# A change to a kernel

A Trainium2 kernel in raw Bass. Each change is traced through the code before it is run; then its result is given, and at the end why.

## The inputs

From the reference program:

~~~python
D_MODEL = 1024
BATCH = 1
SEQ = 1024
DEPTH = 1
DEC_BATCH = 8
DEC_SEQ = 8
PAST_LEN = 8192
PAGE_SIZE = 128
D_MIX = D_MODEL
W_A = D_MIX // 2
W_B = D_MIX - W_A
H_A = 8
H_B = 8
HD_B = W_B // H_B
D_IN = 2 * W_A + 2 * W_B
D_FF = 4 * D_MODEL
CONV_A_WIDTH = 31
CONV_B_WIDTH = 4
RG_C = 8.0
EPS = 1e-6
kernel_name = "hymba_conformer_rglru_adaln_decoder_step"
_drawn_inputs = setup_inputs
def setup_inputs(seed: int = 0) -> dict:
    key = jax.random.key(seed)
    ks = jax.random.split(key, 40)
    f32 = jnp.float32
    def nrm(k, shape, scale):
        return jax.random.normal(k, shape, f32) * scale
    u = jax.random.uniform(ks[0], (DEPTH, W_B), f32, 0.9, 0.999)
    a_base = u ** (1.0 / RG_C)
    lru_lambda = jnp.log(a_base) - jnp.log1p(-a_base)
    return {
        "x_prompt": nrm(ks[1], (BATCH, SEQ, D_MODEL), 1.0),
        "x_sample": nrm(ks[2], (DEC_BATCH, DEC_SEQ, D_MODEL), 1.0),
        "c_prompt": nrm(ks[3], (BATCH, D_MODEL), 1.0),
        "c_sample": nrm(ks[4], (DEC_BATCH, D_MODEL), 1.0),
        "state_conv_a": nrm(ks[5], (DEPTH, DEC_BATCH, CONV_A_WIDTH - 1, W_A), 1.0),
        "state_conv_b": nrm(ks[6], (DEPTH, DEC_BATCH, CONV_B_WIDTH - 1, W_B), 1.0),
        "state_lru_h": nrm(ks[7], (DEPTH, DEC_BATCH, W_B), 0.5),
        "w_ada": nrm(ks[8], (DEPTH, D_MODEL, 6 * D_MODEL), D_MODEL ** -0.5),
        "b_ada": nrm(ks[9], (DEPTH, 6 * D_MODEL), 0.02),
        "g_mix": 1.0 + nrm(ks[10], (DEPTH, D_MODEL), 0.02),
        "w_in": nrm(ks[11], (DEPTH, D_MODEL, D_IN), D_MODEL ** -0.5),
        "b_in": nrm(ks[12], (DEPTH, D_IN), 0.02),
        "conv_a_w": nrm(ks[13], (DEPTH, CONV_A_WIDTH, W_A), CONV_A_WIDTH ** -0.5),
        "conv_a_b": nrm(ks[14], (DEPTH, W_A), 0.02),
        "ln_a_g": 1.0 + nrm(ks[15], (DEPTH, W_A), 0.02),
        "ln_a_b": nrm(ks[16], (DEPTH, W_A), 0.02),
        "conv_b_w": nrm(ks[17], (DEPTH, CONV_B_WIDTH, W_B), CONV_B_WIDTH ** -0.5),
        "conv_b_b": nrm(ks[18], (DEPTH, W_B), 0.02),
        "w_gate_a": nrm(ks[19], (DEPTH, H_B, HD_B, HD_B), HD_B ** -0.5),
        "b_gate_a": nrm(ks[20], (DEPTH, W_B), 0.02),
        "w_gate_x": nrm(ks[21], (DEPTH, H_B, HD_B, HD_B), HD_B ** -0.5),
        "b_gate_x": nrm(ks[22], (DEPTH, W_B), 0.02),
        "lru_lambda": lru_lambda,
        "w_out": nrm(ks[23], (DEPTH, D_MIX, D_MODEL), D_MIX ** -0.5),
        "g_ffn": 1.0 + nrm(ks[24], (DEPTH, D_MODEL), 0.02),
        "w_up": nrm(ks[25], (DEPTH, D_MODEL, D_FF), D_MODEL ** -0.5),
        "w_down": nrm(ks[26], (DEPTH, D_FF, D_MODEL), D_FF ** -0.5),
        "g_final": 1.0 + nrm(ks[27], (D_MODEL,), 0.02),
    }
def setup_inputs(seed=0):
    import zlib
    import numpy as np
    out = dict(_drawn_inputs(seed))
    spreads = {}
    factors = {'g_mix': 2.956,
     'conv_a_b': 8.0,
     'ln_a_g': 22.406,
     'ln_a_b': 23.601,
     'b_gate_a': 8.0,
     'b_gate_x': 8.0,
     'g_ffn': 3.649,
     'g_final': 9.787}
    for name, (base, spread) in spreads.items():
        noise = np.random.default_rng([zlib.crc32(name.encode()), seed]).standard_normal(out[name].shape)
        drawn = base * np.exp(spread * noise) if base else spread * noise
        out[name] = __import__('jax').numpy.asarray(drawn.astype(out[name].dtype))
    for name, factor in factors.items():
        out[name] = (out[name] * factor).astype(out[name].dtype)
    return out
~~~

## The kernel

This version passes the check below. Parts that the changes do not touch are left out, as marked.

~~~python
from contextlib import ExitStack
import concourse.bass as bass
from concourse import mybir
F32 = mybir.dt.float32
F32R = mybir.dt.float32r
ALU = mybir.AluOpType
ACT = mybir.ActivationFunctionType
AX = mybir.AxisListType
P = 128
D = 1024
KD = D // P
SEQ = 1024
NB, TB = 8, 8
SMP = NB * TB
TOK = SEQ + SMP
NT = SEQ // P + 1
WA = 512
J = WA // P
# ... lines 19 to 26 left out
HALF = SEQ // 2
# ... lines 28 to 40 left out
GW = 512
ADA0 = 4
ADA_G = 6 * D // GW
ADA_PLAIN = 2
ADA_S = 6
LATE = ADA_G - ADA0 - ADA_S
ROW_L = 4 * (ADA0 + ADA_S)
# ... lines 48 to 51 left out
def trunk(nc, x_prompt, x_sample, c_prompt, c_sample, state_conv_a, state_conv_b, state_lru_h,
# ... lines 53 to 56 left out
    with ctx:
        def sb(name, shape, dt=F32):
            return ctx.enter_context(nc.sbuf_tensor(name, shape, dt))
        def shared(*layouts):
            out = {}
            for n, layout in enumerate(layouts):
                scope = ExitStack()
                for name, shape, dt in layout:
                    out[name] = scope.enter_context(nc.sbuf_tensor(name, shape, dt))
                if n < len(layouts) - 1:
                    scope.close()
                else:
                    ctx.push(scope)
            return out
        def sem(name):
            return ctx.enter_context(nc.semaphore(name))
        ident = sb("ident", [P, P])
        mean_w = sb("mean_w", [P, P])
        par = sb("par", [P, N_PAR])
        caw = sb("caw", [P, KA * J])
        mod = sb("mod", [P, 48, 9])
        sc_m = sb("sc_m", [P, KD, 9])
        sc_f = sb("sc_f", [P, KD, 9])
        pick = sb("pick", [P, 9])
        c_sig_t = sb("c_sig_t", [P, KD, 9])
        c_t = sb("c_t", [P, KD, 9])
        h_end = sb("h_end", [P, J, 9])
        h0 = sb("h0", [P, NB, J])
        hb = sb("hb", [P, 2, J])
        k4 = sb("k4", [P, 2, J])
        sp = sb("sp", [P, 5, J])
        eps = sb("eps", [P, 1])
        ssq = sb("ssq", [P, 3, NT])
        h0_a = sb("h0_a", [P, NB])
        h_mid = sb("h_mid", [P, J])
        raw = sb("raw", [P, 2, D])
        tail_b = sb("tail_b", [P, J, NB * (KB - 1)])
        tail_bp = sb("tail_bp", [P, J, KB - 1])
# ... lines 95 to 101 stand in the diff
        rx = shared([("conv_a_below", [P, J, TOK], F32), ("smp_prod", [P, 2, SMP, KA], F32)],
                    [("conv_a", [P, J, TOK], F32), ("gel", [P, J, TOK], F32)],
                    [("x2", [P, NT, D], F32)])
        conv_a, smp_prod, gel, x2 = rx["conv_a"], rx["smp_prod"], rx["gel"], rx["x2"]
        rh = shared([("ada0", [P, ADA0, KD, GW], F32)],
                    [("tmp_a", [P, KD, TOK], F32), ("tmp_b", [P, KD, TOK], F32)],
                    [("act_hi", [P, KD, TOK], F32R), ("act_lo", [P, KD, TOK], F32R)])
        ada0, act_hi, act_lo = rh["ada0"], rh["act_hi"], rh["act_lo"]
        tmp_a, tmp_b = rh["tmp_a"], rh["tmp_b"]
        rw = shared([("ld_sa", [120, 2, WA], F32), ("ld_c", [9, 2, D], F32),
                     ("ld_par", [P, 3, P], F32), ("ld_sb", [NB * (KB - 1), WA], F32)],
                    [("lru", [P, J, TOK], F32), ("ga", [P, J, GA_W], F32), ("rec", [P, J, RB_W], F32),
                     ("sg", [P, TOK], F32), ("ada_rows", [P, GW], F32),
                     ("tail_p", [P, J, KA - 1], F32)],
                    [("above_h", [P, J, TOK], F32), ("ada_h", [P, J, GA_W], F32R), ("ada_l", [P, J, RB_W], F32R)],
                    [("aw_hi", [P, 2, D], F32R), ("aw_lo", [P, 2, D], F32R)],
                    [("wb_hi", [P, KD, D], F32R), ("wb_lo", [P, KD, D], F32R)])
        ld_sa, ld_c, ld_par, ld_sb = (rw[n] for n in ("ld_sa", "ld_c", "ld_par", "ld_sb"))
        lru, ga, rec, sg, wb_hi, wb_lo = (rw[n] for n in ("lru", "ga", "rec", "sg", "wb_hi", "wb_lo"))
        tail_p = rw["tail_p"]
        cb = ga[:, :, 0:TOK]
        ada_rows, aw_hi, aw_lo = rw["ada_rows"], rw["aw_hi"], rw["aw_lo"]
        ada_h, ada_l = rw["ada_h"][:, :, KA - 1:KA - 1 + D], rw["ada_l"][:, :, KB - 1:KB - 1 + D]
        rg = shared([("gt_p", [P, D], F32), ("gt_s", [SMP, D], F32)],
                    [("wg", [P, 2, J, P], F32), ("rstd", [P, TOK], F32)])
        wg, rstd, gt_p, gt_s = rg["wg"], rg["rstd"], rg["gt_p"], rg["gt_s"]
        rt = shared([("sq", [P, J, CH], F32)], [("relu", [P, 2, CH], F32), ("relu2", [P, 2, CH], F32)],
                    [("stage", [P, 4, WA], F32)], [("raw_ada", [P, 2, 2 * GW], F32)], [("xn", [P, 2, D], F32)])
        raw_ada = rt["raw_ada"]
        sq, relu, relu2, stage, xn = rt["sq"], rt["relu"], rt["relu2"], rt["stage"], rt["xn"]
        ps = ctx.enter_context(nc.psum_tensor("ps", [P, 8, 512], F32))
        c_in, par_in, sa_in, wg_in = (sem(n) for n in ("c_in", "par_in", "sa_in", "wg_in"))
        x_in = [sem(f"x_in{t}") for t in range(NT)]
        ada0_in = [[sem(f"ada0_in{g}_{h}") for h in range(2)] for g in range(ADA0)]
        raw_in = [sem("raw_in0"), sem("raw_in1")]
        gf_in, stored = sem("gf_in"), sem("stored")
# ... lines 138 to 143 stand in the diff
        act_ord, dve_ord = sem("act_ord"), sem("dve_ord")
        c_sig, c_silu, c_tr, c_cp = sem("c_sig"), sem("c_silu"), sem("c_tr"), sem("c_cp")
        par_tr, par_cp, sa_tr, sa_cp = sem("par_tr"), sem("par_cp"), sem("sa_tr"), sem("sa_cp")
        ada0_used, ada0_hi, ada0_lo, ada0_free = (sem(n) for n in ("ada0_used", "ada0_hi", "ada0_lo", "ada0_free"))
        ada_hi, ada_lo, ada_used = sem("ada_hi"), sem("ada_lo"), sem("ada_used")
        rows_out, ada_tr, ada_evac = sem("rows_out"), sem("ada_tr"), sem("ada_evac")
        c_zero = sem("c_zero")
        std_done, xn_done = sem("std_done"), sem("xn_done")
        tr_done, hf_d, hf_a = sem("tr_done"), sem("hf_d"), sem("hf_a")
        xt_done, mf_a, mf_d, mh_a, mh_d = (sem(n) for n in ("xt_done", "mf_a", "mf_d", "mh_a", "mh_d"))
        nhi_done, nlo_done = sem("nhi_done"), sem("nlo_done")
        nlo_even, nlo_odd = sem("nlo_even"), sem("nlo_odd")
        sc_done = sem("sc_done")
        hi_ready, lo_ready = sem("hi_ready"), sem("lo_ready")
        strip_a, strip_b = sem("strip_a"), sem("strip_b")
        evac_a, evac_b = sem("evac_a"), sem("evac_b")
        ga_ready, conva_tap, convb_tap = sem("ga_ready"), sem("conva_tap"), sem("convb_tap")
        smp_ready, smp_sum, smp_bias = sem("smp_ready"), sem("smp_sum"), sem("smp_bias")
        gated, tails = sem("gated"), sem("tails")
        st_tr, st_cp = sem("st_tr"), sem("st_cp")
        gate_a, gate_x = sem("gate_a"), sem("gate_x")
        a_done, th_done, q_done, m_done, h_done, yb_done = (
            sem(n) for n in ("a_done", "th_done", "q_done", "m_done", "h_done", "yb_done"))
        k_done = sem("k_done")
        mean_done, xc_done, sq_done, var_done, sd_done, xs_done, sig_done, ya_done = (
            sem(n) for n in ("mean_done", "xc_done", "sq_done", "var_done", "sd_done", "xs_done",
                             "sig_done", "ya_done"))
        yhi_done, ylo_done = sem("yhi_done"), sem("ylo_done")
        yah_done, yal_done, a2_done, hend_done = (sem(n) for n in ("yah_done", "yal_done", "a2_done", "hend_done"))
        gt_mm, gt_cp = sem("gt_mm"), sem("gt_cp")
        tile_done, rmw_done = sem("tile_done"), sem("rmw_done")
        up_done, up_evac, r2_done, ffhi_done, fflo_done = (
            sem(n) for n in ("up_done", "up_evac", "r2_done", "ffhi_done", "fflo_done"))
        fin_y = sem("fin_y")
        ga_s = ga[:, :, GA_P:GA_W].rearrange("p j (b s) -> p j b s", s=GA_S)
# ... lines 179 to 182 left out
        wada_v = w_ada[0].rearrange("(k p) n -> p k n", p=P)
# ... lines 184 to 196 left out
        def wait(eng, s, value):
            if not isinstance(value, int) or value > 0:
                eng.wait_ge(s, value)
# ... lines 200 to 208 left out
        def unit(u):
            q, k = u // KD, u % KD
            return k, slice(q * GW, (q + 1) * GW), 2 + u % 6
        xu = xn[:, :, :].rearrange("p s (h c) -> p (s h) c", c=GW)
# ... lines 213 to 215 left out
        def _(sp):
            def load_x(t):
                src = x_prompt[0, t * P:(t + 1) * P, :] if t < NT - 1 else xs_rows
                sp.dma_start(x2[0:rows[t], t, :], src).then_inc(x_in[t], 16)
            def load_piece(n_ge, slot, src, view):
                wait(sp, lo_ready, n_ge)
                dst = raw_k[:, slot, :, :] if view else raw[:, slot, :]
                sp.dma_start(dst, src).then_inc(raw_in[slot], 16)
            def load_ada(m, i):
                wait(sp, ada_lo, 4 * m + i - 1)
                sp.dma_start(raw_ada[:, i % 2, :].rearrange("p (k n) -> p k n", n=GW),
                             wada_v[:, 2 * i:2 * i + 2, bass.ds(m * GW + ADA0 * GW, GW)]).then_inc(ada_in[i % 2], 16)
            sp.wait_ge(c_in, 32)
            for g in range(ADA0):
                for h in range(2):
                    sp.dma_start(ada0[:, g, 4 * h:4 * h + 4, :],
                                 wada_v[:, 4 * h:4 * h + 4, g * GW:(g + 1) * GW]).then_inc(ada0_in[g][h], 16)
                if g == ADA0 - 1:
                    for s in range(2):
                        load_piece(0, s, win_v[:, :, s * WA:s * WA + P], True)
                for t in ((0,), (1, 2), (3,), (4, 5, 6, 7, 8))[g]:
                    load_x(t)
            sp.wait_ge(nlo_even, KD + 1)
            sp.wait_ge(nlo_odd, KD)
            for m in range(2 * J):
                if m < 2 * J - 1:
                    nxt, apart = ((m + 1) * P, WA) if m < J - 1 else (2 * WA + (m + 1 - J) * 2 * P, P)
                    for s in range(2):
                        load_piece(2 * m + s + 1, s, win_v[:, :, nxt + s * apart:nxt + s * apart + P], True)
                if 0 < m <= ADA_S:
                    load_ada(m - 1, 2)
                    load_ada(m - 1, 3)
                if m < ADA_S:
                    load_ada(m, 0)
# ... lines 250 to 257 stand in the diff
            load_out(1)
            sp.wait_ge(strip_a, 2 * J * NC)
            load_late(0, 0)
            load_late(0, 2)
            load_out(2)
            load_out(3)
            sp.wait_ge(strip_b, 2 * J * NC)
            load_late(0, 1)
            load_late(0, 3)
            load_out(4)
            load_late(1, 0)
            load_out(5)
            load_out(6)
            load_late(1, 2)
            load_out(7)
            load_late(1, 1)
            load_late(1, 3)
            for a in range(2, LATE):
                for i in LATE_ORDER:
                    load_late(a, i)
            half_rows = 4 * (KA - 1)
            sp.wait_ge(st_cp, 5)
            sp.dma_start(ca_prompt[0, 0], stage[0:KA - 1, 2, :]).then_inc(staged_out, 16)
            for h in range(2):
                sp.dma_start(ca_sample[0, 4 * h:4 * h + 4].rearrange("b s c -> (b s) c"),
                             stage[0:half_rows, h, :]).then_inc(staged_out, 16)
            sp.dma_start(cb_prompt[0, 0], stage[64:64 + KB - 1, 2, :]).then_inc(staged_out, 16)
            sp.dma_start(cb_sample[0].rearrange("b s c -> (b s) c"),
                         stage[32:32 + NB * (KB - 1), 2, :]).then_inc(staged_out, 16)
            sp.wait_ge(yah_done, 2)
            sp.wait_ge(yal_done, 2)
            for t in range(4):
                load_x(t)
            sp.wait_ge(yhi_done, 2 * J)
            sp.wait_ge(ylo_done, 2 * J)
# ... lines 293 to 309 left out
            with sp.Fori(0, NBLK - 1) as b:
                mlp(b, False)
            mlp(NBLK - 1, True)
            sp.wait_ge(hi_ready, W_MLP0 + 8 * NBLK)
            sp.wait_ge(lo_ready, W_MLP0 + 8 * NBLK)
            sp.dma_start(raw[:, 0, :], g_final.partition_broadcast(P)).then_inc(gf_in, 16)
            for t in range(NT):
                sp.wait_ge(fin_y, t + 1)
                dst = y_prompt[0, t * P:(t + 1) * P, :] if t < NT - 1 else ys_rows
                sp.dma_start(dst, x2[0:rows[t], t, :]).then_inc(stored, 16)
            sp.wait_ge(stored, 16 * NT)
        @block.gpsimd
        def _(pool):
            pool.memset(ident[:, :], 0.0).then_inc(pool_ord, 1)
            pool.wait_ge(pool_ord, 1)
            pool.affine_select(out=ident[:, :], in_=ident[:, :], compare_op=ALU.not_equal, fill=1.0,
                               base=0, pattern=[[-1, P]], channel_multiplier=1).then_inc(pool_set, 1)
            pool.memset(mean_w[:, :], 1.0 / WA).then_inc(pool_set, 1)
# ... lines 328 to 334 left out
            def strip_lo(n, slot, used, count):
                wait(pool, used, count)
# ... lines 337 to 356 left out
            def sample_taps(j, slot):
                pool.wait_ge(ga_ready, 2 * j + 3)
                wait(pool, smp_sum, j - 1)
# ... lines 360 to 363 left out
            def step(m):
                if m < 2 * J - 1:
                    strip_lo(2 * m + 2, 0, strip_a, NC * (m + 1))
                if 0 < m <= ADA_S:
# ... lines 368 to 371 left out
                if m < ADA_S:
# ... lines 373 to 375 left out
                if m < ADA_S:
# ... lines 377 to 410 left out
            for j in range(J):
# ... lines 412 to 415 left out
                wait(pool, q_done, j)
                pool.tensor_tensor(a2[:, :], a_t[j], a_t[j], ALU.mult).then_inc(a2_done, 1)
            pool.wait_ge(st_tr, 3)
            pool.wait_ge(ada_tr, ADA0 + ADA_S)
            pool.wait_ge(ada_evac, ADA0 + ADA_S)
# ... lines 421 to 452 left out
        def _(act):
# ... lines 454 to 479 left out
            act.activation(stk[:, :, 0:9], c_t[:, :, :], ACT.Copy).then_inc(c_cp, 1)
# ... lines 481 to 486 left out
            def modulate(n, t, scale, shift0, slot, lo_sem, free):
                hf = xn[:, slot, :].rearrange("p (k c) -> p k c", c=P)
                if t < NT - 1:
                    act.wait_ge(tr_done, n + 1)
                    wait(act, lo_sem, free)
# ... lines 492 to 498 left out
                act.activation(act_hi[:, :, t * P:t * P + rows[t]], hf[:, :, 0:rows[t]], ACT.Copy).then_inc(nhi_done, 1)
            def hi(n, slot, dst, loaded):
                act.wait_ge(raw_in[slot], loaded)
                act.activation(dst, raw[:, slot, :], ACT.Copy).then_inc(hi_ready, 1)
            def strip_hi(n, slot, used, count):
                wait(act, used, count)
                hi(n, slot, w_hi[:, slot, :], 16 * (n // 2 + 1))
            def group_rows(g, bank):
                act.activation(ada_rows[:, :], ps[:, bank, :], ACT.Copy).then_inc(rows_out, 1)
# ... lines 508 to 513 left out
            def ada_split(m, i):
                q, slot = 4 * m + i, i % 2
                wait_apart(act, ada_in[slot], 16 * (2 * m + i // 2 + 1))
                wait(act, ada_used, q - 1)
                act.activation(aw_hi[:, slot, :], raw_ada[:, slot, :],
                               ACT.Copy).then_inc(ada_hi, 1)
            def rows9(g):
                act.wait_ge(ada0_used, g + 1)
                act.activation(ada_rows[0:9, :], ps[0:9, 6 + g % 2, :], ACT.Copy).then_inc(rows_out, 1)
            def ada0_high(e):
                g, i = ADA_PLAIN + e // 4, e % 4
                act.wait_ge(ada0_in[g][i // 2], 16)
                wait(act, ada0_free, e - 3)
                act.activation(ada_h[:, e % 4, :], ada0[:, g, 2 * i:2 * i + 2, :].rearrange("p a b -> p (a b)"),
                               ACT.Copy).then_inc(ada0_hi, 1)
# ... lines 529 to 531 left out
            for g, w in ((0, w_gate_a), (1, w_gate_x)):
                for half in range(2):
                    at = slice(64 * half, 64 * half + 64)
                    act.dma_start(wg[at, g, :, at], w[0].rearrange("(j h) i o -> h i j o", h=2)[half]).then_inc(wg_in, 16)
            norm_x(0)
            act.wait_ge(par_cp, 1)
            own(act.activation(sp[:, 0, :], par[:, C_LAM:C_LAM + J], ACT.Abs))
            act.activation(sp[:, 1, :], sp[:, 0, :], ACT.Exp, scale=-1.0).then_inc(k_done, 1)
            act.wait_ge(k_done, 2)
            act.activation(sp[:, 3, :], sp[:, 2, :], ACT.Ln).then_inc(k_done, 1)
# ... lines 542 to 563 left out
            def unit_full(u):
                k, cols, bank = unit(u)
                act.wait_ge(xt_done, u + 1)
                wait(act, nlo_even, u // 2 - 1)
                act.activation(xu[:, u % 4, :], ps[:, bank, :], ACT.Identity, scale=sc_m[:, k, 0:1],
                               bias=mod[:, M_SHM + k, 0:1]).then_inc(mf_a, 1)
            def unit_high(u):
                k, cols, _ = unit(u)
                act.wait_ge(mf_d, u // 2 + 1)
                act.activation(act_hi[:, k, cols], xu[:, u % 4, :], ACT.Copy).then_inc(mh_a, 1)
# ... lines 574 to 583 left out
            act.activation(act_hi[:, :, SEQ:TOK], xs, ACT.Copy).then_inc(mh_a, 1)
# ... lines 585 to 604 left out
            def step(m, out_a, out_b):
                turned = ADA0 + m - 2
                if 2 <= m <= ADA_S + 1:
                    act.wait_ge(ada_used, 4 * (m - 1))
                    group_rows(turned, 6)
                for c in range(NC):
                    if c == (1 if m == 2 * J - 1 else 2) and 2 <= m <= ADA_S + 1:
# ... lines 612 to 614 left out
                if m < 2 * J - 1:
                    act.wait_ge(raw_in[0], 16 * (m + 2))
                    act.activation(w_hi[:, 0, :], raw[:, 0, :], ACT.Copy).then_inc(hi_ready, 1)
                if m <= ADA_S:
# ... lines 619 to 623 left out
                if m < 2 * J - 1:
                    act.wait_ge(raw_in[1], 16 * (m + 2))
                    act.activation(w_hi[:, 1, :], raw[:, 1, :], ACT.Copy).then_inc(hi_ready, 1)
                if m < ADA_S:
# ... lines 628 to 645 left out
            for s in range(2):
                act.wait_ge(raw_in[s], 32)
                act.activation(w_hi[:, s, :], raw[:, s, :], ACT.Copy).then_inc(hi_ready, 1)
# ... lines 649 to 702 left out
            w_out_hi(4)
            recurrence(2)
            act.wait_ge(q_done, 2)
            w_out_hi(5)
            recurrence(3)
            def span(h):
                return slice(0, HALF) if h == 0 else slice(HALF, TOK)
            def roots(h):
                for j in range(J):
                    act.wait_ge(q_done, j + 1)
                    act.activation(m_t[j][:, span(h)], m_t[j][:, span(h)], ACT.Sqrt).then_inc(m_done, 1)
            def yb_hi(h, j):
                act.wait_ge(yb_done, J * h + j + 1)
                if h == 1:
                    act.wait_ge(hend_done, j + 1)
                at = slice(h * HALF, (h + 1) * HALF)
                ins = act.activation(act_hi[:, J + j, at], gel[:, j, at], ACT.Copy)
                if h == 1:
                    ins = act.activation(stk[:, J + j, 0:SMP], gel[:, j, SEQ:TOK], ACT.Copy)
                ins.then_inc(yhi_done, 1)
            def ya(h):
                act.wait_ge(xs_done, NC)
                at = span(h)
                for i in range(J):
                    last = act.activation(conv_a[:, i, at], conv_a[:, i, at], ACT.Silu,
                                          scale=par[:, C_LNG + i:C_LNG + i + 1], bias=par[:, C_LNB + i:C_LNB + i + 1])
                last.then_inc(ya_done, 1)
                act.wait_ge(ya_done, h + 1)
                at = slice(h * HALF, (h + 1) * HALF)
                ins = act.activation(act_hi[:, 0:J, at], conv_a[:, :, at], ACT.Copy)
                if h == 1:
                    ins = act.activation(stk[:, 0:J, 0:SMP], conv_a[:, :, SEQ:TOK], ACT.Copy)
                ins.then_inc(yah_done, 1)
            roots(0)
# ... lines 737 to 742 stand in the diff
            ya(1)
            def gates_out(first, bank_p, bank_s):
                act.wait_ge(gt_mm, first + 1)
                act.activation(gt_p[:, :], ps[:, bank_p:bank_p + 2, :].rearrange("p a b -> p (a b)"), ACT.Copy).then_inc(gt_cp, 1)
                act.wait_ge(gt_mm, first + 2)
                act.wait_ge(xs_done, NC)
                act.activation(gt_s[:, :], ps[0:SMP, bank_s:bank_s + 2, :].rearrange("p a b -> p (a b)"), ACT.Copy).then_inc(gt_cp, 1)
            gates_out(0, 4, 2)
            for j in range(J):
                yb_hi(1, j)
            act.wait_ge(st_tr, 6)
            act.activation(h_st[:, :], ps[0:9, 6, :], ACT.Copy).then_inc(st_cp, 1)
            act.wait_ge(st_cp, 6)
            act.wait_ge(staged_out, 16 * 5)
            act.dma_start(h_prompt[0], h_st[0:1, :]).then_inc(staged_out, 16)
            act.dma_start(h_sample[0], h_st[1:9, :]).then_inc(staged_out, 16)
            act.wait_ge(sc_done, 2)
            for t in range(NT):
                n = NT + t
                if t == 3:
                    act.wait_ge(staged_out, 16 * 7)
                    strip_hi(W_MLP0, 0, strip_a, 0)
                    strip_hi(W_MLP0 + 1, 1, strip_b, 0)
                if t > 0:
                    modulate(t - 1, t - 1, sc_f, M_SHF, 1, nlo_done, t - 1)
                def free():
                    act.wait_ge(rmw_done, t + 1)
                    wait(act, tr_done, t)
                norm(n, t, x2, xn[:, 0, :], free)
            modulate(NT - 1, NT - 1, sc_f, M_SHF, 1, nlo_done, 0)
            def mlp(b, last):
                n = W_MLP0 + 2 + 8 * b
                half = W_MLP0 // 2 + 1 + 4 * b
                def down(i, at, slot):
                    hi(n, slot, wb_hi[:, i, :], 16 * (half + at // 2 + 1))
                def strip(at, slot, count):
                    wait(act, up_done, count)
                    hi(n, slot, w_hi[:, slot, :], 16 * (half + at // 2 + 1))
                def relu_sq(i):
                    for c in range(NC):
# ... lines 783 to 785 left out
                        wait(act, r2_done, 12 * b + q - 1)
# ... lines 787 to 821 left out
        def _(dve):
# ... lines 823 to 828 left out
            dve.tensor_tensor(c_t[:, :, :], ps[:, 0, 0:9 * KD].rearrange("p (k c) -> p k c", c=9), c_sig_t[:, :, :],
                              ALU.mult).then_inc(c_silu, 1)
            dve.wait_ge(pool_set, 1)
            dve.tensor_scalar(stk[:, :, :], ident[:, :].unsqueeze(1).broadcast_to([P, KD, P]), 0.0, None,
                              ALU.mult).then_inc(c_zero, 1)
            dve.tensor_tensor(pick[:, :], ident[:, 0:9], ident[:, C_LO:C_LO + 9], ALU.add).then_inc(c_zero, 1)
# ... lines 835 to 842 left out
            dve.tensor_tensor(stk[:, :, C_LO:C_LO + 9], c_t[:, :, :],
# ... lines 844 to 853 left out
            def modulate(n, t, scale, shift0, slot, free, lo_sem):
                hf = xn[:, slot, :].rearrange("p (k c) -> p k c", c=P)
                dve.wait_ge(tr_done, n + 1)
                wait(dve, nhi_done, free)
# ... lines 858 to 877 left out
                cols = slice(t * P, t * P + rows[t])
# ... lines 879 to 890 left out
            e_, u_, ln_, w_ = (sp[:, n, :] for n in (1, 2, 3, 4))
# ... lines 892 to 917 left out
            dve.wait_ge(ada_evac, ADA0)
            scales(sc_m, M_SCM, C_GMIX)
            dve.wait_ge(sc_done, 1)
            def unit_full(u):
                k, cols, bank = unit(u)
                dve.wait_ge(xt_done, u + 1)
                wait(dve, nlo_odd, u // 2 - 1)
# ... lines 925 to 1007 left out
            def square(c):
                t0, w = c * CH, CW[c]
                dve.wait_ge(xc_done, c + 1)
                dve.wait_ge(ada_used, 4 * ADA_S)
# ... lines 1012 to 1041 left out
            staged(0, stage[0:KA - 1, 2, :], KA - 1)
            gated_input(0)
            staged(1, stage[0:half_rows, 0, :], half_rows)
            gated_input(1)
            staged(2, stage[0:half_rows, 1, :], half_rows)
            gated_input(2)
            staged(3, stage[64:64 + KB - 1, 2, :], KB - 1)
            gated_input(3)
            staged(4, stage[32:32 + NB * (KB - 1), 2, :], NB * (KB - 1))
# ... lines 1051 to 1054 left out
            def recur(h, j):
                at = slice(0, HALF) if h == 0 else slice(HALF, TOK)
# ... lines 1057 to 1062 left out
                own(dve.scalar_tensor_tensor(out=g_t[j][:, at], in0=m_t[j][:, at], scalar=0.5, in1=g_t[j][:, at],
                                             op0=ALU.mult, op1=ALU.mult))
                if h == 1:
                    dve.scalar_tensor_tensor(out=g_t[j][:, HALF:HALF + 1], in0=a_t[j][:, HALF:HALF + 1],
                                             scalar=h_mid[:, j:j + 1], in1=g_t[j][:, HALF:HALF + 1],
                                             op0=ALU.mult, op1=ALU.add)
                    own(dve.tensor_tensor(firsts(g_t[j]), firsts(g_t[j]), h0_a[:, :], ALU.add))
                dve.tensor_tensor_scan(m_t[j][:, at], a_t[j][:, at], g_t[j][:, at], 0.0, ALU.mult,
                                       ALU.add).then_inc(h_done, 1)
                dve.wait_ge(h_done, J * h + j + 1)
                if h == 0:
                    dve.tensor_copy(h_mid[:, j:j + 1], m_t[j][:, HALF - 1:HALF])
                dve.tensor_tensor(gel[:, j, at], m_t[j][:, at], gel[:, j, at], ALU.mult).then_inc(yb_done, 1)
            def ya_lo(h):
                at = slice(h * HALF, (h + 1) * HALF)
                dve.wait_ge(yah_done, h + 1)
                ins = dve.tensor_tensor(act_lo[:, 0:J, at], conv_a[:, :, at], act_hi[:, 0:J, at].bitcast(F32), ALU.subtract)
                if h == 1:
                    ins = dve.tensor_tensor(stk[:, 0:J, SMP:P], conv_a[:, :, SEQ:TOK],
                                            stk[:, 0:J, 0:SMP].bitcast(F32), ALU.subtract)
                ins.then_inc(yal_done, 1)
            def yb_lo(h, j):
                at = slice(h * HALF, (h + 1) * HALF)
                dve.wait_ge(yhi_done, J * h + j + 1)
                ins = dve.tensor_tensor(act_lo[:, J + j, at], gel[:, j, at], act_hi[:, J + j, at].bitcast(F32),
                                        ALU.subtract)
                if h == 1:
                    ins = dve.tensor_tensor(stk[:, J + j, SMP:P], gel[:, j, SEQ:TOK], stk[:, J + j, 0:SMP].bitcast(F32),
                                            ALU.subtract)
                ins.then_inc(ylo_done, 1)
            for j in range(J):
                recur(0, j)
            ya_lo(0)
            for j in range(J):
                yb_lo(0, j)
            for j in range(J):
                recur(1, j)
# ... lines 1100 to 1106 stand in the diff
            dve.wait_ge(ada_evac, ADA0 + ADA_S)
            dve.wait_ge(late_mod, 1)
            scales(sc_f, M_SCF, C_GFFN)
            def add_tile(t, bank, first):
                src = ps[:, bank:bank + 2, :].rearrange("p a b -> p (a b)")
                if t < NT - 1:
                    dve.tensor_tensor(src, src, gt_p[:, :], ALU.mult).then_inc(gated, 1)
                    dve.wait_ge(gated, first + 1)
                    dve.tensor_tensor(x2[:, t, :], x2[:, t, :], src, ALU.add).then_inc(rmw_done, 1)
                else:
                    dve.tensor_tensor(src[0:SMP], src[0:SMP], gt_s[:, :], ALU.mult).then_inc(gated, 1)
                    dve.tensor_tensor(src[SMP:P], src[SMP:P], gt_s[:, :], ALU.mult).then_inc(gated, 1)
                    dve.wait_ge(gated, first + 2)
                    dve.tensor_tensor(x2[0:SMP, t, :], x2[0:SMP, t, :], src[0:SMP], ALU.add).then_inc(gated, 1)
                    dve.wait_ge(gated, first + 3)
                    dve.tensor_tensor(x2[0:SMP, t, :], x2[0:SMP, t, :], src[SMP:P], ALU.add).then_inc(rmw_done, 1)
            GATED = NT - 1 + 3
            dve.wait_ge(gt_cp, 2)
            dve.wait_ge(sc_done, 2)
            for t in range(NT):
                n = NT + t
                dve.wait_ge(x_in[t], 32)
                dve.wait_ge(tile_done, t + 1)
                add_tile(t, out_bank(t), t)
                if t > 0:
                    modulate(t - 1, t - 1, sc_f, M_SHF, 1, t - 1, nlo_done)
                wait(dve, tr_done, t)
                scale_rows(n, t, x2, xn[0:rows[t], 0, :])
            modulate(NT - 1, NT - 1, sc_f, M_SHF, 1, NT - 1, nlo_done)
            def squares(b):
                for q in range(12):
                    i, c = q // NC, q % NC
                    r, f = relu[:, q % 2, 0:CW[c]], relu2[:, q % 2, 0:CW[c]]
                    dve.wait_ge(up_evac, 12 * b + q + 1)
                    dve.tensor_tensor(f, r, r, ALU.mult).then_inc(r2_done, 1)
# ... lines 1142 to 1144 left out
                    cols = slice(c * CH, c * CH + n)
# ... lines 1146 to 1175 left out
        def _(pe):
            mm = nc.tensor.matmul
            pe.wait_ge(pool_set, 1)
            pe.wait_ge(c_in, 32)
            for k in range(KD):
                last = nc.tensor.transpose(ps[:, 0, 9 * k:9 * k + 9], ld_c[0:9, 0, k * P:(k + 1) * P], ident[0:9, 0:9])
            last.then_inc(c_tr, 1)
            def ada_plain(g):
                for h in range(2):
                    pe.wait_ge(ada0_in[g][h], 16)
                    for k in range(4 * h, 4 * h + 4):
                        last = mm(ps[0:9, 6 + g % 2, :], c_t[:, k, :], ada0[:, g, k, :], start=(k == 0), stop=(k == KD - 1))
                last.then_inc(ada0_used, 1)
            def ada(i, bank, wh, wl, used):
                for h in range(2):
                    c = stk[:, 2 * i + h, :]
                    mm(ps[:, bank, :], c, wh[:, h * GW:(h + 1) * GW], start=(i == 0 and h == 0), stop=False)
                    last = mm(ps[:, bank, :], c, wl[:, h * GW:(h + 1) * GW], start=False, stop=(i == 3 and h == 1))
                last.then_inc(used, 1)
            def group_turn(g, bank, col):
                pe.wait_ge(rows_out, g + 1)
                for i in range(4):
                    last = mm(ps[:, bank, col + 9 * i:col + 9 * i + 9], ada_rows[:, i * P:(i + 1) * P], pick[:, :],
                              start=True, stop=True)
                last.then_inc(ada_tr, 1)
            def turn(n, t, src):
# ... lines 1202 to 1206 left out
                for k in range(KD):
                    last = nc.tensor.transpose(ps[:, b + k // 4, (k % 4) * P:(k % 4) * P + r],
                                               src[0:r, k * P:(k + 1) * P], ident[0:r, 0:r])
                last.then_inc(tr_done, 1)
            def turn_unit(u):
# ... lines 1212 to 1214 left out
                for i in range(4):
# ... lines 1216 to 1218 left out
                    last = nc.tensor.transpose(ps[:, bank, i * P:(i + 1) * P], x2[:, t, k * P:(k + 1) * P], ident[:, :])
                last.then_inc(xt_done, 1)
            def turn_samples():
                pe.wait_ge(xn_done, NT)
                pe.wait_ge(mf_a, 6)
                for k in range(KD):
                    last = nc.tensor.transpose(ps[:, 6, k * SMP:(k + 1) * SMP], x2[0:SMP, NT - 1, k * P:(k + 1) * P],
                                               ident[0:SMP, 0:SMP])
                last.then_inc(xt_done, 1)
            def turn9(g):
                pe.wait_ge(rows_out, g + 1)
                for i in range(4):
                    at = P + 36 * g + 9 * i
                    last = mm(ps[:, 0, at:at + 9], ada_rows[0:9, i * P:(i + 1) * P], ident[0:9, 0:9], start=True, stop=True)
# ... lines 1233 to 1237 left out
            def group_turn0(g):
                pe.wait_ge(rows_out, g + 1)
                for i in range(4):
                    at = P + 36 * g + 9 * i
                    last = mm(ps[:, 0, at:at + 9], ada_rows[:, i * P:(i + 1) * P], pick[:, :], start=True, stop=True)
# ... lines 1243 to 1246 left out
            nc.tensor.transpose(ps[:, 1, 0:N_PAR], ld_par[0:N_PAR, 0, :], ident[0:N_PAR, 0:N_PAR])
            nc.tensor.transpose(ps[:, 1, P:P + KA * J], ld_par[0:KA * J, 1, :], ident[0:KA * J, 0:KA * J])
            nc.tensor.transpose(ps[:, 1, 256:288], ld_par[0:32, 2, :], ident[0:32, 0:32])
            for j in range(J):
                last = nc.tensor.transpose(ps[:, 1, 288 + 24 * j:312 + 24 * j], ld_sb[:, j * P:(j + 1) * P],
                                           ident[0:24, 0:24])
# ... lines 1253 to 1255 left out
            for h in range(2):
                for j in range(J):
                    last = nc.tensor.transpose(ps[:, 2 + h, 120 * j:120 * j + 120], ld_sa[:, h, j * P:(j + 1) * P],
                                               ident[0:120, 0:120])
# ... lines 1260 to 1276 left out
            def strip(slot, bank, c, done):
                for k in range(KD):
# ... lines 1279 to 1281 left out
                    mm(out, wh, xh, start=(k == 0), stop=False)
                    mm(out, wh, xl, start=False, stop=False)
                    last = mm(out, wl, xh, start=False, stop=(k == KD - 1))
                last.then_inc(done, 1)
            def mean(c, bank, src, done):
                for j in range(J):
                    last = mm(ps[:, bank, 0:CW[c]], mean_w[:, :], src(j), start=(j == 0), stop=(j == J - 1))
# ... lines 1289 to 1294 left out
            def var_a(c):
                pe.wait_ge(sq_done, c + 1)
                if c == 1:
                    pe.wait_ge(ada_evac, ADA0 + ADA_S)
# ... lines 1299 to 1301 left out
            def step(m, last=False):
                for s, done in ((0, strip_a), (1, strip_b)):
                    pe.wait_ge(hi_ready, 2 * m + s + 1)
                    pe.wait_ge(lo_ready, 2 * m + s + 1)
                    for c in range(NC):
                        out, count = ((evac_b, NC * m - 1), (evac_b, NC * m), (evac_a, NC * m + 1),
                                      (evac_a, NC * m + 2), (evac_a, NC * m + 3), (evac_b, NC * m + 1))[3 * s + c]
                        wait(pe, out, count)
                        strip(s, (s + c) % 2, c, done)
                        if isinstance(m, int) and s == 0 and c == 0 and 2 <= m <= ADA_S + 1:
                            group_turn(ADA0 + m - 2, 7, 0)
                        if isinstance(m, int) and c > 0 and m <= ADA_S:
# ... lines 1314 to 1327 left out
                    pe.wait_ge(nlo_odd, (4, 8, 8)[c])
                    for s, done in ((0, strip_a), (1, strip_b)):
                        if c == 0:
                            pe.wait_ge(hi_ready, s + 1)
                            pe.wait_ge(lo_ready, s + 1)
                        strip(s, 2 * c + s, c, done)
                        if c == 0 and s == 0:
                            turn_unit(14)
                            turn_unit(15)
                            turn_samples()
                pe.wait_ge(evac_a, NC)
            pe.wait_ge(par_cp, 4)
            pe.wait_ge(sa_cp, 2)
            pe.wait_ge(ada_evac, ADA0)
            first_step()
            for m in range(1, 2 * J - 1):
                step(m)
            step(2 * J - 1, True)
            pe.wait_ge(wg_in, 64)
            pe.wait_ge(xc_done, NC)
            def turn_state(n, bank, r, src):
                wait(pe, st_cp, n)
                for j in range(J):
                    last = nc.tensor.transpose(ps[0:r, bank, j * P:(j + 1) * P], src(j), ident[:, :])
                last.then_inc(st_tr, 1)
            def recurrent_gates(j):
                pe.wait_ge(convb_tap, 2 * KB * (j + 1))
                for g, done, out in ((0, gate_a, evac_a), (1, gate_x, evac_b)):
                    for c in range(NC):
                        if j > 0:
                            pe.wait_ge(out, NC * (2 * J + j) - 2 + c)
                        if j == 0 and 3 * g + c == 5:
                            pe.wait_ge(sd_done, 1)
                        mm(ps[:, 3 * g + c, 0:CW[c]], wg[:, g, j, :], cb[:, j, c * CH:c * CH + CW[c]],
                           start=True, stop=True).then_inc(done, 1)
# ... lines 1363 to 1373 stand in the diff
            pe.wait_ge(tails, 1)
            pe.wait_ge(sd_done, NC)
# ... lines 1376 to 1391 stand in the diff
                    g = mod[:, row0 + k, :]
                    last = mm(ps[:, bank_p + k // 4, (k % 4) * P:(k % 4 + 1) * P], g[:, 0:1].broadcast_to([P, P]),
                              ident[:, :], start=True, stop=True)
                last.then_inc(gt_mm, 1)
                for k in range(KD):
                    last = mm(ps[0:SMP, bank_s + k // 4, (k % 4) * P:(k % 4 + 1) * P],
                              gt_tok[:, int(row0 == M_GTF), k, :], ident[:, :],
                              start=True, stop=True)
                last.then_inc(gt_mm, 1)
            pe.wait_ge(evac_a, 3 * J * NC)
            pe.wait_ge(evac_b, 3 * J * NC)
# ... lines 1403 to 1408 stand in the diff
                        middle()
                    ready(k)
                    halves = [(ps[:, bank + h, :], wb_hi[:, k, h * 512:(h + 1) * 512],
                               wb_lo[:, slots[k], h * 512:(h + 1) * 512]) for h in range(2)]
                    end = k == n_k - 1
                    if t < NT - 1:
                        ah, al = act_k(k)
                        for out, wh, wl in halves:
                            mm(out, ah, wh, start=(k == 0), stop=False)
                            mm(out, ah, wl, start=False, stop=False)
                        for out, wh, wl in halves:
                            last = mm(out, al, wh, start=False, stop=end)
                    else:
                        for out, wh, wl in halves:
                            mm(out, stk[:, k, :], wh, start=(k == 0), stop=False)
                            last = mm(out, stk[:, k, :], wl, start=False, stop=end)
                last.then_inc(tile_done, 1)
            def w_out_ready(k):
                pe.wait_ge(hi_ready, W_OUT0 + k + 1)
                pe.wait_ge(lo_ready, W_OUT0 + k + 1)
            for t in range(NT):
                if t >= 3:
                    pe.wait_ge(rmw_done, 2 if t < 5 else t - 1)
                if t % 4 == 0 and t < NT - 1:
                    h = t // 4
                    pe.wait_ge(yhi_done, J * (h + 1))
                    pe.wait_ge(ylo_done, J * (h + 1))
                    pe.wait_ge(yah_done, h + 1)
                    pe.wait_ge(yal_done, h + 1)
                if t == 1:
                    pe.wait_ge(gt_cp, 2)
                tile_product(t, out_bank(t), KD,
                             lambda k: (act_hi[:, k, t * P:(t + 1) * P], act_lo[:, k, t * P:(t + 1) * P]),
                             w_out_ready if t == 0 else lambda k: None, LO_SLOT,
                             (lambda: turn(2, 2, xn[:, 0, :])) if t == 4 else None)
                if t == 1:
                    pe.wait_ge(hend_done, J)
                    for j in range(J):
                        last = nc.tensor.transpose(ps[0:9, 6, j * P:(j + 1) * P], h_end[:, j, :], ident[:, :])
# ... lines 1448 to 1456 left out
            def mlp(b, first):
                n = W_MLP0 + 8 * b
                for i in range(FI):
                    at = (0, 1, 4, 7)[i]
                    pe.wait_ge(hi_ready, n + at + 1)
                    pe.wait_ge(lo_ready, n + at + 1)
                    if i == 1:
                        pe.wait_ge(rmw_done, NT * b + NT - 1)
                    for c in range(NC):
# ... lines 1466 to 1472 left out
                        wait(pe, up_evac, 12 * b + 3 * i + c - 5)
# ... lines 1474 to 1502 left out
_OUTS = [(1, SEQ, D), (NB, TB, D), (1, 1, KA - 1, WA), (1, 1, KB - 1, WA), (1, 1, WA),
         (1, NB, KA - 1, WA), (1, NB, KB - 1, WA), (1, NB, WA)]
# ... lines 1505 to 1519 left out
~~~

## The check

Each version is built for the chip and then run in the instruction-level simulator with its race detector on. The run must end, and the outputs must be finite and agree with the reference within bounds. A version can fail by a data race, a semaphore race, a deadlock, NaN or inf, wrong values, a read of memory that it has not written, or a refusal by the build. The simulator fills memory that was never written with NaN and refuses most reads of bytes that still belong to an earlier tile.

## Change 1, to the kernel above

~~~diff
--- before.py
+++ after.py
@@ -95,7 +95,7 @@
         rr = shared([("tail_a", [P, J, NB * (KA - 1)], F32)],
                     [("gt_tok", [P, 2, KD, SMP], F32)])
         tail_a, gt_tok = rr["tail_a"], rr["gt_tok"]
-        rs = shared([("h_st", [9, WA], F32)], [("ada_late", [P, 4, KD, P], F32)],
+        rs = shared([("h_st", [9, WA], F32)], [("ada_late", [P, KD, GW], F32)],
                     [("w_hi", [P, 2, D], F32R), ("w_lo", [P, 2, D], F32R)])
         h_st, ada_late, w_hi, w_lo = (rs[n] for n in ("h_st", "ada_late", "w_hi", "w_lo"))
         stk = sb("stk", [P, KD, P], F32R)
@@ -138,6 +138,7 @@
         ada_in = [sem("ada_in0"), sem("ada_in1")]
         late_in = [sem(f"late_in{i}") for i in range(4)]
         late_used, late_mod = sem("late_used"), sem("late_mod")
+        late_rows, late_turn = sem("late_rows"), sem("late_turn")
         staged_out = sem("staged_out")
         pool_set = sem("pool_set")
         pool_ord = sem("pool_ord")
@@ -250,8 +251,8 @@
                     load_ada(m, 1)
             def load_late(a, i):
                 wait(sp, late_used, 4 * (a - 1) + (0, 2, 1, 3)[i] + 1)
-                at = (ADA0 + ADA_S + a) * GW + i * P
-                sp.dma_start(ada_late[:, i, :, :], wada_v[:, :, at:at + P]).then_inc(late_in[i], 16)
+                at, ks = (ADA0 + ADA_S + a) * GW, slice(2 * i, 2 * i + 2)
+                sp.dma_start(ada_late[:, ks, :], wada_v[:, ks, at:at + GW]).then_inc(late_in[i], 16)
             def load_out(k):
                 load_piece(W_OUT0 + k - 1, k % 2, w_out[0, k * P:(k + 1) * P, :], False)
             load_out(0)
@@ -737,6 +738,10 @@
             w_out_hi(6)
             w_out_hi(7)
             roots(1)
+            act.wait_ge(late_used, 4 * LATE)
+            for a in range(LATE):
+                at = slice(32 * a, 32 * a + 9)
+                act.activation(stage[at, 3, :], ps[at, 7, :], ACT.Copy).then_inc(late_rows, 1)
             ya(0)
             for j in range(J):
                 yb_hi(0, j)
@@ -1100,7 +1105,7 @@
             ya_lo(1)
             for j in range(J):
                 yb_lo(1, j)
-            dve.wait_ge(late_used, 4 * LATE)
+            dve.wait_ge(late_turn, LATE)
             b_late = par[:, C_BADA + ROW_L:C_BADA + 48].unsqueeze(2).broadcast_to([P, 48 - ROW_L, 9])
             dve.tensor_tensor(mod[:, ROW_L:48, :], ps[:, 7, 0:9 * (48 - ROW_L)].rearrange("p (r c) -> p r c", c=9),
                               b_late, ALU.add).then_inc(late_mod, 1)
@@ -1363,11 +1368,19 @@
             def late_piece(q):
                 a, i = q // 4, LATE_ORDER[q % 4]
                 pe.wait_ge(late_in[i], 16 * (a + 1))
-                at = 36 * a + 9 * i
-                for k in range(KD):
-                    last = mm(ps[:, 7, at:at + 9], ada_late[:, i, k, :], c_t[:, k, :],
+                for k in (2 * i, 2 * i + 1):
+                    last = mm(ps[32 * a:32 * a + 9, 7, :], c_t[:, k, :], ada_late[:, k, :],
                               start=(k == 0), stop=(k == KD - 1))
                 last.then_inc(late_used, 1)
+            def turn_late():
+                pe.wait_ge(late_rows, LATE)
+                for a in range(LATE):
+                    at = slice(32 * a, 32 * a + 9)
+                    wait(pe, late_turn, a)
+                    for i in range(4):
+                        last = mm(ps[:, 7, 36 * a + 9 * i:36 * a + 9 * i + 9], stage[at, 3, i * P:(i + 1) * P],
+                                  ident[at, at], start=True, stop=True)
+                    last.then_inc(late_turn, 1)
             pe.wait_ge(evac_a, 2 * J * NC)
             pe.wait_ge(evac_b, 2 * J * NC)
             recurrent_gates(0)
@@ -1376,16 +1389,19 @@
             turn_state(0, 6, KA - 1, lambda j: tail_p[:, j, :])
             recurrent_gates(1)
             late_piece(0)
+            late_piece(1)
             turn_state(1, 6, 4 * (KA - 1), lambda j: tail_a[:, j, 0:120])
             recurrent_gates(2)
-            late_piece(1)
+            late_piece(2)
+            late_piece(3)
             turn_state(2, 6, 4 * (KA - 1), lambda j: tail_a[:, j, 120:240])
             recurrent_gates(3)
             pe.wait_ge(tails, 2)
             turn_state(3, 6, KB - 1, lambda j: tail_bp[:, j, :])
-            late_piece(2)
+            late_piece(4)
+            late_piece(5)
             turn_state(4, 6, NB * (KB - 1), lambda j: tail_b[:, j, :])
-            for q in range(3, 4 * LATE):
+            for q in range(6, 4 * LATE):
                 late_piece(q)
             def gates(row0, bank_p, bank_s):
                 for k in range(KD):
@@ -1403,6 +1419,7 @@
             pe.wait_ge(st_cp, 5)
             pe.wait_ge(tails, 3)
             gates(M_GTM, 4, 2)
+            turn_late()
             def tile_product(t, bank, n_k, act_k, ready, slots, middle=None):
                 for k in range(n_k):
                     if middle is not None and k == n_k // 2:
~~~

### Trace

1. The hunks in order.
 - `ada_late` becomes `[P, KD, GW]` instead of `[P, 4, KD, P]`, in the memory shared with `h_st` and `w_hi`/`w_lo`.
 - Semaphores `late_rows` and `late_turn` are new.
 - `load_late` fetches k rows 2i and 2i+1 over 512 columns, instead of all k over 128.
 - ACT waits for `late_used` 8, then copies bank 7 rows 0..8 and 32..40 into `stage[..., 3, :]`.
 - DVE waits on `late_turn` instead of `late_used`.
 - `late_piece` puts `c_t` stationary and writes `ps[32a:32a+9, 7, :]`; `turn_late` turns `stage` rows into bank 7 columns 0..71.
 - Pieces 0..5 move earlier on PE, and `turn_late` follows `gates(M_GTM, 4, 2)`.

2. Sizes: `ADA_G` = 6·1024/512 = 12, so `LATE` = 12−4−6 = 2. `ada_late` is 8·512·4 = 16384 bytes per partition, as was 4·8·128·4. No space grows.

3. Does a load land on strip weights still in use? Piece i covers floats 1024i to 1024i+1023. `w_hi` slots 0 and 1 hold floats 0..2047, `w_lo` slots 0 and 1 hold 2048..4095. Pieces 0 and 2 are slot 0 of each and follow the `strip_a` wait; pieces 1 and 3 are slot 1 and follow `strip_b`. The old layout had the same float ranges, so each load overwrites only released strips.

4. Reuse for a = 1: waits are 4·0+(0,2,1,3)[i]+1, thus 1, 3, 2, 4 for i = 0..3. With issue order 0, 2, 1, 3, piece (0,i) completes at exactly that count. `LATE_ORDER` itself is left out, but SP's printed first loads and this tuple agree on 0, 2, 1, 3. `late_in[i]` goes 16 then 32, and the second DMA starts only after PE consumed the first, so no mixing of increments.

5. Accumulation: with that order k runs 0,1,4,5,2,3,6,7. `start` is on k = 0, first, and `stop` on k = 7, last. The group for a = 0 owns quadrant 0 of bank 7, and a = 1 quadrant 1. The Trainium skill (PSUM) says the first matmul clears the bank only over the quadrants written, so a = 1 starting does not disturb a = 0. The eight groups never interleave within a quadrant: q 0..3 precede 4..7.

6. Operands: `c_t[:, k, :]` is [128, 9], `ada_late[:, k, :]` [128, 512], output [9, 512], one full bank, as `ada_plain` does. Output partitions 0 and 32 are legal column tiles. `c_t` is written long before and was read here already.

7. Who holds bank 7 meanwhile? Printed users: `recurrent_gates` takes 0..5, `turn_state` 6, `gates` 2..5. `group_turn` used 7 earlier, and `sd_done` NC has been waited for before the first piece. ACT reads bank 7 after `late_used` 8; PE writes it again only after `late_rows` 2. DVE reads only after `late_turn` 2. No two engines meet there.

8. `turn_late`: the stationary operand is `stage[32a:32a+9, 3, i*P:(i+1)*P]`, moving `ident[at, at]`, a 9×9 identity on the same partitions. The output [128, 9] goes to 36a+9i = 9(4a+i), which DVE's view reads as row 4a+i, column c. Feature i·128+p of group a matches the old placement. Are a = 0 and a = 1 different row tiles in one bank, which the skill names as a collision? Yes, but `wait(pe, late_turn, a)` for a = 1 waits for 1, an increment on the completion of a = 0's last matmul. That closes it.

9. `stage` slot 3 is bytes 6144..8191, shared with `raw_ada` slot 1 and `xn` slot 1. `raw_ada` readers finish before PE's `ada` matmuls, and PE waits for `sd_done` NC. Both precede `late_used` 8. Later `xn` slot 1 is written by `modulate`, which waits for `tr_done` of a `turn` that PE issues after `turn_late`; matmuls complete in program order by the skill. `staged` uses slots 0..2 only. PE reads only rows that ACT wrote. So no stale or unwritten bytes.

10. Deadlock from earlier pieces? `late_piece(1)` needs only load (0,2), issued after `strip_a`. `late_piece(2)` needs load (0,1), behind `load_out(3)`, hence `lo_ready` W_OUT0+2: low parts of w_out pieces 0 and 1. PE now stands there before `turn_state(2)` and `recurrent_gates(3)`. Could those low parts need `turn_state(2)`, since pool waits for `st_tr` 3? That wait stands after pool's j loop, which includes `q_done` 3.

11. `q_done` 3 needs ACT's `recurrence(2)`, behind `w_out_hi(4)`, behind `load_out(4)`, behind low parts 0..2. Were these after pool's loop, the earlier version would already have locked. So they do not come after it; the exact lines are left out.

12. `late_piece(4)` needs low parts 0..2, and `late_piece(5)`, behind `load_out(6)`, parts 0..4. Only `turn_state(4)` and later is now held back. DVE has reached `gated_input(3)`, so `q_done` 4 is available for `roots(0)`. Part 4's lines are omitted; its hi precedes `recurrence(2)`, and no printed wait ties its lo to `st_tr` 5 or `st_cp` 5. Pieces 6 and 7 follow `load_out(7)` and need parts 0..5; `w_out_hi(7)`, before ACT's new wait, needs that load too.

13. ACT at `late_used` 8: PE's remaining pieces do not need `ya`, by step 12. PE at `late_rows` 2 has already issued the gates that `gates_out` needs, so ACT proceeds. DVE at `late_turn` 2 sits after `yb_lo(1, j)`; nothing in `turn_late` waits on DVE after that. The chain ends.

14. `h_st` overlaps `ada_late` k = 0; its ACT write needs `st_tr` 6, after PE's pieces. Removing DVE's direct `late_used` wait loses nothing: `late_turn` implies it.

15. Forecast: no certain fault. The riskiest new access is the pair of row tiles into bank 7, closed by `wait(pe, late_turn, a)`; the residual doubt is the unseen low-part schedule behind `late_piece(5)`. The version should run clean and give equal values.

Verdict before the run: it passes the check (chance of passing: 80 in 100).

### Result

The version passed the check. It also gave the right result on a Trainium2 chip.

## Why change 1 passed

A near version failed with a data race:

~~~text
PsumBankConflict: PSUM bank conflict (core 0): PE WRITE(ps) and the earlier PE WRITE(ps) both use PSUM bank 7, partitions 0-31, and nothing orders them: the earlier instruction is PE instruction #1535 and engine PE is only synchronized with PE instructions through #1515. PSUM collision: two Tensor Engine matmuls from different row tiles (stationary operands at SBUF partitions 0 and 32, tiling mode 32x128) write the same PSUM bank quadrant (partitions 0-127 and 0-127) without ordering. The PE array runs different row tiles of one tiling mode concurrently; on trn2 this is NRT error 1004 (PSUM_COLLISION) at 4 or more fp32 columns per matmul and silently wrong sums at 1-2 columns.
[cut]
~~~

From that version to this one:

~~~diff
--- before.py
+++ after.py
@@ -1106,5 +1106,5 @@
             for j in range(J):
                 yb_lo(1, j)
-            dve.wait_ge(late_turn, 1)
+            dve.wait_ge(late_turn, LATE)
             b_late = par[:, C_BADA + ROW_L:C_BADA + 48].unsqueeze(2).broadcast_to([P, 48 - ROW_L, 9])
             dve.tensor_tensor(mod[:, ROW_L:48, :], ps[:, 7, 0:9 * (48 - ROW_L)].rearrange("p (r c) -> p r c", c=9),
@@ -1377,8 +1377,9 @@
                 for a in range(LATE):
                     at = slice(32 * a, 32 * a + 9)
+                    wait(pe, late_turn, a)
                     for i in range(4):
                         last = mm(ps[:, 7, 36 * a + 9 * i:36 * a + 9 * i + 9], stage[at, 3, i * P:(i + 1) * P],
                                   ident[at, at], start=True, stop=True)
-                last.then_inc(late_turn, 1)
+                    last.then_inc(late_turn, 1)
             pe.wait_ge(evac_a, 2 * J * NC)
             pe.wait_ge(evac_b, 2 * J * NC)
~~~

The place most easily broken is `turn_late`. For a = 0 its stationary operand `stage[at, 3, ...]` starts at SBUF partition 0, for a = 1 at partition 32, so the two sets of four matmuls are different row tiles. Both write `ps[:, 7, ...]`, all 128 partitions of bank 7, at columns 0..35 and 36..71. Disjoint columns do not help: the Trainium skill's PSUM page says different row tiles may not access one bank at the same time and that software must order them.

What orders them is `wait(pe, late_turn, a)` together with `last.then_inc(late_turn, 1)` inside the loop over a. For a = 1, PE waits until the last matmul of a = 0 has completed. `dve.wait_ge(late_turn, LATE)` then makes DVE wait for both sets.

The near version had no such wait and a single increment after the loop. Its message names exactly this: two PE writes of bank 7, "stationary operands at SBUF partitions 0 and 32, tiling mode 32x128", with nothing ordering them. PE's issue order alone was not accepted. The message gives NRT error 1004 at 4 or more fp32 columns per matmul; here each writes 9.

The trace in hindsight. Step 8 decided it: it named the two row tiles and the wait that orders them. Step 12 is right that pieces 6 and 7 follow `load_out(7)`: after `load_out(6)` comes `load_late(1, 2)`, then `load_out(7)`, `load_late(1, 1)`, `load_late(1, 3)`. With order 0, 2, 1, 3, piece 5 is (1, 2), and 6 and 7 are (1, 1) and (1, 3). Step 1 is false in "Pieces 0..5 move earlier on PE": piece 0 keeps its place after `recurrent_gates(1)`, and only pieces 1 to 5 move. Step 5 is false in "The eight groups": there are eight pieces but two accumulation groups, one per value of a; its conclusion holds. Steps 10 to 12 rested on left-out Pool lines for the low parts, and step 4 inferred `LATE_ORDER`. The pass settles the deadlock doubt, and step 9's partly unseen users of `stage` slot 3 gave no reported fault.

To carry over. When a change makes successive matmuls of one tiling mode take stationary operands from different 32-partition row groups, check whether their outputs share a PSUM bank and quadrant, and whether a semaphore wait on completion or an explicit drain separates them, since PE queue order is not enough there.
